# A change to a kernel

A Trainium2 kernel in raw Bass. Each change is traced through the code before it is run; then its result is given, and at the end why.

## The inputs

From the reference program:

~~~python
D_MODEL = 1024
BATCH = 1
SEQ = 256
DEPTH = 2
N_A = DEPTH // 2
N_B = DEPTH - N_A
N_META = 16
A_EXPAND = 128
A_HEADS = D_MODEL // A_EXPAND
A_DV = D_MODEL // A_HEADS
A_CHUNK = 64
B_HEADS = 16
B_HDIM = D_MODEL // B_HEADS
Q_BLOCK = 128
FG_BIAS_INIT = 2.0
D_FF = ((8 * D_MODEL // 3 + 63) // 64) * 64
CONV_W = 3
EPS = 1e-6
N_MIXERS = 2
N_GDN_LAYERS = (DEPTH + N_MIXERS - 1) // N_MIXERS
N_MLA_LAYERS = DEPTH // N_MIXERS
GDN_HEADS = 8
GDN_HEAD_DIM = 128
GDN_KEY_DIM = GDN_HEADS * GDN_HEAD_DIM
GDN_VALUE_DIM = GDN_HEADS * GDN_HEAD_DIM
GDN_CONV = 4
GDN_CHUNK = 64
GDN_IN = 2 * GDN_KEY_DIM + 2 * GDN_VALUE_DIM + 2 * GDN_HEADS
MLA_HEADS = 8
MLA_NOPE = 128
MLA_ROPE = 64
MLA_V = 128
MLA_Q_RANK = 384
MLA_KV_RANK = 256
MLA_IN = MLA_Q_RANK + MLA_KV_RANK + MLA_ROPE
ROPE_THETA = 10000.0
D_FF_2 = ((8 * D_MODEL + 3 * 256 - 1) // (3 * 256)) * 256
N_MOD = 6
_drawn_inputs = setup_inputs
def setup_inputs(seed=0):
    out = dict(first_inputs(seed))
    for name, value in second_inputs(seed + 1).items():
        if name != "x":
            out[name + "_2"] = value
    return out
def setup_inputs(seed=0):
    import zlib
    import numpy as np
    out = dict(_drawn_inputs(seed))
    spreads = {}
    factors = {'ada_b_2': 4.253,
     'norm_mix_g_2': 7.288,
     'norm_ffn_g_2': 5.751,
     'gdn_norm_g_2': 8.0,
     'mla_q_norm_g_2': 8.0,
     'mla_kv_norm_g_2': 8.0,
     'mla_w_uq_2': 2.704}
    for name, (base, spread) in spreads.items():
        noise = np.random.default_rng([zlib.crc32(name.encode()), seed]).standard_normal(out[name].shape)
        drawn = base * np.exp(spread * noise) if base else spread * noise
        out[name] = __import__('jax').numpy.asarray(drawn.astype(out[name].dtype))
    for name, factor in factors.items():
        out[name] = (out[name] * factor).astype(out[name].dtype)
    return out
~~~

## The kernel

This version passes the check below. Parts that the changes do not touch are left out, as marked.

~~~python
from contextlib import ExitStack
import concourse.bass as bass
from concourse import mybir
F32 = mybir.dt.float32
F32R = mybir.dt.float32r
ALU = mybir.AluOpType
ACT = mybir.ActivationFunctionType
AX = mybir.AxisListType
P = 128
D = 1024
KD = D // P
META = 16
# ... lines 13 to 16 left out
FF_TILES = 22
HALF_FF = FF_TILES // 2
# ... lines 19 to 21 left out
SLOTS = 4
LEAD = 3
ITEM = 16 * P
# ... lines 25 to 40 left out
A_ITEMS = [f"a_f{g}" for g in range(4)] + [f"a_{x}{g}" for g in range(4) for x in "qv"] + [f"a_g{g}" for g in range(4)]
MLA_ITEMS = ["mq0", "mq1", "mk0", "mv0", "mq2", "mk1", "mv1"]
STREAM = ([(name, 1, 16) for name in A_ITEMS] + [("a_out", 4, 16), ("up0", 22, 16), ("down0", 16, 11)]
          + [(f"fox_q{g}", 1, 16) for g in range(4)] + [("fox_gate", 1, 8)]
          + [(f"fox_{part}{g}", 1, 16) for g in range(4) for part in "kv"]
          + [("b_out", 4, 16), ("up1", 22, 16), ("down1", 16, 11)]
# ... lines 47 to 50 left out
SOURCE = {"fox_gate": ("fg", 0)} | {f"mq{_g}": ("uq", (_g + 2) % 3) for _g in range(3)}
# ... lines 52 to 57 left out
for _name, _n, _every in (("a_out", 4, 1), ("up0", 22, 4), ("down0", 16, 2), ("up1", 22, 4),
                          ("down1", 16, 2), ("gu0", 22, 2), ("dn0", 1, 1), ("gu1", 8, 2)):
    MOD_HOSTS[_name] = (_at, _every, -(-_n // _every))
    _at += -(-_n // _every)
MOD_ITEMS = 48
# ... lines 63 to 68 stand in the diff
        self.base = 0
    def at(self, n):
        return self.base + n
    def passed(self, n):
        self.base += n
def fused_model(nc, w, params_d, consts_d, hT_d, c_d, pos_d, out_d):
    with ExitStack() as ctx:
        def sbuf(c, name, shape, dt=F32):
            return c.enter_context(nc.sbuf_tensor(name, shape, dt))
# ... lines 78 to 87 left out
        raw = sbuf(ctx, "raw", [P, SLOTS, ITEM])
        w_hi = sbuf(ctx, "w_hi", [P, SLOTS, ITEM], F32R)
# ... lines 90 to 92 left out
        def sig(name):
            if name not in sigs:
                sigs[name] = Signal(ctx, nc, name)
            return sigs[name]
# ... lines 97 to 104 left out
        raw_loaded = [ctx.enter_context(nc.semaphore(f"raw_loaded{s}")) for s in range(SLOTS)]
# ... lines 106 to 109 left out
        starts, at = {}, 0
        for name, n, blocks in STREAM:
            starts[name] = (at, n, blocks)
# ... lines 113 to 115 left out
        def item_of(r):
            for name, (first, n, blocks) in starts.items():
                if first <= r < first + n:
                    if name in SHORT_LAST and r == first + n - 1:
                        blocks = KD
                    return name, first, n, blocks
        def each(eng, lo, hi, body, head=2):
# ... lines 123 to 127 left out
            if turns >= 2:
                with eng.Fori(0, turns) as t:
                    for s in range(SLOTS):
                        body(t * SLOTS + (i + s), s, t + i // SLOTS)
                i += turns * SLOTS
# ... lines 133 to 138 stand in the diff
                sp.wait_ge(lo_split.sem, r - (SLOTS - 1))
            source, at = SOURCE.get(name, (name, 0))
            if name in SHORT_LAST and isinstance(r, int) and r == first + n - 1:
# ... lines 142 to 147 stand in the diff
        mod_loaded = [ctx.enter_context(nc.semaphore(f"mod_loaded{s}")) for s in range(2)]
        mod_used = sig("mod_used")
        mod_made = sig("mod_made")
        def mod_load(sp, room, a, s):
            sp.dma_start(room[:, s, :, :], mod_w[a, :, :].rearrange("p (t k) -> p t k", t=2)).then_inc(mod_loaded[s], 16)
# ... lines 153 to 163 left out
            d = modf[:, at:at + 2] if isinstance(at, int) else modf[:, bass.ds(at, 2)]
            dve.tensor_tensor(d, mod_sum[:, s, :], par("ada_b", at, 2), ALU.add).then_inc(mod_made.sem, 1)
        def short_item(r):
            return isinstance(r, int) and item_of(r)[0] in SHORT_LAST and r == item_of(r)[1] + item_of(r)[2] - 1
        def by_part(s):
# ... lines 169 to 183 stand in the diff
                                  ALU.subtract).then_inc(lo_split.sem, 1)
# ... lines 185 to 193 stand in the diff
            first, n, blocks = starts[name]
            cut = max(first, first + n - LEAD - (name in SHORT_LAST))
            each(eng, first, cut, step, head)
            for r in range(cut, first + n):
                step(r, r % SLOTS, r // SLOTS)
        class Product:
            def __init__(self, name, tiles, k_tiles, x_hi, x_lo, cols, act_out=None, dve_out=None, pool_out=None,
# ... lines 201 to 203 left out
                first, n, blocks = starts[name]
                width = cols[1] - cols[0]
                last_item = first + n - 1 if name in SHORT_LAST else None
                def each_item(eng, step, head):
                    if last_item is None:
                        each(eng, first, first + n, step, head)
                    else:
                        each(eng, first, last_item, step, head)
# ... lines 212 to 222 left out
                ahead = LEAD + SLOTS
# ... lines 224 to 242 left out
                def sync(sp):
                    def step(r, s, turn):
                        if not isinstance(r, int):
                            load(sp, name, r + ahead, (s + ahead) % SLOTS)
                        elif r + ahead < ring_end:
                            load(sp, item_of(r + ahead)[0], r + ahead, (s + ahead) % SLOTS)
# ... lines 249 to 265 left out
                    for r in range(cut, first + n):
                        step(r, r % SLOTS, r // SLOTS)
                def scalar(act):
                    def step(r, s, turn):
                        early = not act_late or isinstance(r, int) and r == first + n - 1
# ... lines 271 to 283 stand in the diff
                        entry.act(act)
                    if work_free:
                        act.wait_ge(mod_used.sem, work_free)
                    if sqrt_next:
                        act.activation(std[:, 0:1], eps_col[:, 0:1], ACT.Sqrt)
                    if resid:
                        resid.act_first(act, first)
                    steps(act, name, step, head)
                def vector(dve):
                    def step(r, s, turn):
                        early = not act_late or isinstance(r, int) and r == first + n - 1
# ... lines 295 to 313 stand in the diff
                        resid.dve_first(dve)
                    steps(dve, name, step, head)
                def gpsimd(pool):
                    if entry and entry.pool:
                        entry.pool(pool)
                    if pool_out:
                        each_item(pool, lambda r, s, turn: pool_out(pool, r - first, (s - first) % SLOTS), head)
                def tensor(pe):
                    def both_tiles(r, s):
                        for k in range(k_tiles):
                            pe.wait_ge(x_ready.sem, x_ready.at(x_step * (k // x_pair + 1) + x_off))
                            for t in range(tiles):
                                o = where(r, s, t)[:, 0:width]
                                b = slice((t * k_tiles + k) * P, (t * k_tiles + k + 1) * P)
                                pe.matmul(o, w_hi[:, s, b], x_hi[:, k, cols[0]:cols[1]], start=k == 0, stop=False)
                                pe.matmul(o, w_hi[:, s, b], x_lo[:, k, cols[0]:cols[1]], start=False, stop=False)
                                last = pe.matmul(o, w_lo[:, s, b], x_hi[:, k, cols[0]:cols[1]], start=False,
                                                 stop=k == k_tiles - 1)
                        return last
                    def step(r, s, turn):
# ... lines 334 to 342 left out
                        k0 = HALF_FF * ((s - first) % 2) if halves else 0
# ... lines 344 to 348 left out
                        for t in range(0 if both else 1 if isinstance(r, int) and r == last_item else tiles):
                            o = where(r, s, t)[:, 0:width]
                            for k in range(opened if isinstance(r, int) and r <= first + 1 else 0, k_tiles):
                                b = slice((t * k_tiles + k) * P, (t * k_tiles + k + 1) * P)
                                xk = k0 + k
                                begin = xk == 0
                                end = xk == (FF_TILES if halves else k_tiles) - 1
                                if entry and isinstance(r, int) and r == first and t == 0:
                                    pe.wait_ge(entry.split.sem, entry.split.at(k + 1))
# ... lines 358 to 364 stand in the diff
                                between(pe, r - first)
                        if both and between:
                            between(pe, 0)
                        last.then_inc(item_done.sem, 1)
                        local = (s - first) % SLOTS
                        j = r - first
                        if sums and halves and local % 2 == 0 and (not isinstance(r, int) or j >= 2):
                            at = turn * (SLOTS // 2) + (s - first - 2) // 2
                            add_up(at, (local // 2 + 1) % 2)
# ... lines 374 to 387 left out
                def opening(pe, i):
                    r, s = first + i, (first + i) % SLOTS
                    pe.wait_ge(lo_split.sem, r + 1)
                    for k in range(opened):
                        pe.wait_ge(x_ready.sem, x_ready.at(x_step * (k + 1)))
                        for t in range(tiles):
                            o = where(r, s, t)[:, 0:width]
                            b = slice((t * k_tiles + k) * P, (t * k_tiles + k + 1) * P)
                            pe.matmul(o, w_hi[:, s, b], x_hi[:, k, cols[0]:cols[1]], start=k == 0, stop=False)
                            pe.matmul(o, w_hi[:, s, b], x_lo[:, k, cols[0]:cols[1]], start=False, stop=False)
                            pe.matmul(o, w_lo[:, s, b], x_hi[:, k, cols[0]:cols[1]], start=False, stop=False)
                self.opening = opening
                def passed():
                    if sums:
                        branch_squared.passed(KD)
                        branch_copied.passed(KD)
                        branch_summed.passed(KD)
                    if entry:
# ... lines 406 to 411 stand in the diff
                self.passed = passed
        one_room = work[:, :, :].rearrange("p k t -> p (k t)")[:, 0:2 * D].rearrange("p (s t k) -> p s t k", s=1, t=2)
        def mod_room(scope, name):
            if name in MOD_HOSTS:
                return sbuf(scope, f"mod_w_{name}", [P, 2 if 2 * MOD_HOSTS[name][1] <= SLOTS and MOD_HOSTS[name][2] > 1 else 1, 2, D])
        def run(*products):
# ... lines 418 to 438 left out
            for p in products:
                p.passed()
# ... lines 441 to 445 left out
        def branch_out(name, tiles, cols, squares, halves):
            width = cols[1] - cols[0]
# ... lines 448 to 466 left out
        def item_ready(eng, name, j):
            eng.wait_ge(item_done.sem, j + (starts[name][0] + 1))
        class Streamed:
            def __init__(self, tag, name, halves, gate, squares, x_hi=None, x_lo=None, scale=None, shift=None):
                tiles = 1 if halves else 2
                added, high, split, squared, gathered, summed, rooted, inverted = (
# ... lines 473 to 487 left out
                def act_first(act, first):
                    if scale is not None:
                        act.wait_ge(item_done.sem, first)
                        d = shift.unsqueeze(2).broadcast_to([P, KD, 2])
                        act.activation(x_hi[:, :, SEQ:SEQ + 2], d, ACT.Copy).then_inc(high.sem, 1)
                def dve_first(dve):
                    if scale is not None:
                        dve.wait_ge(high.sem, high.at(1))
                        d = shift.unsqueeze(2).broadcast_to([P, KD, 2])
                        dve.tensor_tensor(x_lo[:, :, SEQ:SEQ + 2], d, x_hi[:, :, SEQ:SEQ + 2].bitcast(F32),
                                          ALU.subtract).then_inc(split.sem, 1)
# ... lines 499 to 508 left out
                def act_out(act, j, s, where):
                    if halves and s % 2 == 0:
                        return
                    for t, at, slot in places(j, s):
# ... lines 513 to 515 left out
                        if scale is not None:
                            act.activation(row(x_hi, at, 0, SEQ), row(h, at, META, T1), ACT.Copy,
                                           scale=col(scale, at)).then_inc(high.sem, 1)
                        act.activation(squares[:, slot, 0:SEQ], row(h, at, META, T1), ACT.Square).then_inc(squared.sem, 1)
                def dve_late(dve, j, s, where):
                    if scale is None or halves and s % 2 == 0:
                        return
                    for t, at, _ in places(j, s):
                        dve.wait_ge(high.sem, high.at(at + 2))
                        dve.scalar_tensor_tensor(row(x_lo, at, 0, SEQ), row(h, at, META, T1), col(scale, at),
                                                 row(x_hi, at, 0, SEQ).bitcast(F32), ALU.mult,
                                                 ALU.subtract).then_inc(split.sem, 1)
# ... lines 528 to 552 left out
            def passed(self):
                for s_, n_ in self.counts:
                    s_.passed(n_)
        class NormEntry:
# ... lines 557 to 654 left out
            def passed(self):
                for s_, n_ in self.counts:
                    s_.passed(n_)
        class HeadNormEntry:
            def __init__(self, o, n, width, gain, gate, x_hi, x_lo, head_sq):
                names = ("head_squared", "head_summed", "head_logged", "head_rstd", "head_gated", "head_normed", "x_high",
                         "x_split")
                squared, summed, logged, ready, gated, normed, high, x_split = map(sig, names)
                self.split = x_split
                self.counts = [(s_, n) for s_ in (squared, summed, logged, ready, gated, normed, high, x_split)]
                def act(act):
                    def high_part(k):
                        act.wait_ge(normed.sem, normed.at(k + 1))
                        act.activation(x_hi[:, k, 0:width], work[:, k, 0:width], ACT.Copy).then_inc(high.sem, 1)
# ... lines 669 to 689 left out
                def dve(dve):
                    def low(k):
                        dve.wait_ge(high.sem, high.at(k + 1))
                        dve.tensor_tensor(x_lo[:, k, 0:width], work[:, k, 0:width], x_hi[:, k, 0:width].bitcast(F32),
                                          ALU.subtract).then_inc(x_split.sem, 1)
# ... lines 695 to 706 left out
            def passed(self):
                for s_, n_ in self.counts:
                    s_.passed(n_)
# ... lines 710 to 722 left out
        def up_product(layer, x_hi, x_lo, a_hi, a_lo, cols, up, conv, phase, entry):
# ... lines 724 to 729 left out
            tapped, conved, silued, multiplied, high, halved = (sig("tapped"), sig("conved"), sig("silued"),
# ... lines 731 to 733 left out
            is_last = lambda j: isinstance(j, int) and j == n - 1
            both_taps = lambda tap: conv_last[:, layer * 3 + tap:layer * 3 + tap + 1]
            def act_out(act, j, s, where):
# ... lines 737 to 745 left out
                for t, dst in ((0, gate), (1, value)):
                    act.activation(dst[:, s % 2, :], where(t)[:, lead:width_in], ACT.Copy,
                                   scale=par("conv", j + ((layer * 3 + 2) * 2 + t) * FF_TILES)).then_inc(tapped.sem, 1)
            def dve_out(dve, j, s, where):
                if not conv:
                    return
                for tap in (1, 0):
# ... lines 753 to 763 left out
                    for t, dst in ((0, gate), (1, value)):
# ... lines 765 to 769 left out
                        last = dve.scalar_tensor_tensor(
                            d, where(t)[:, lead + skip - back:width_in - back],
                            par("conv", j + ((layer * 3 + tap) * 2 + t) * FF_TILES), d, ALU.mult, ALU.add)
                        last.then_inc(conved.sem, 1)
            def act_late(act, j, s, where):
                if conv:
                    act.wait_ge(conved.sem, conved.at(j * 4 + (2 if is_last(j) else 3)))
                if not isinstance(j, int) or j >= 2:
                    act.wait_ge(multiplied.sem, multiplied.at(j - 1))
                if is_last(j):
                    act.activation(value[0:HALF_P, s % 2, :], gate[HALF_P:P, s % 2, :], ACT.Copy).then_inc(silued.sem, 1)
                    act.activation(act_s[0:HALF_P, s % 2, :], gate[0:HALF_P, s % 2, :], ACT.Silu).then_inc(silued.sem, 1)
# ... lines 782 to 784 left out
            def dve_late(dve, j, s, where):
                dve.wait_ge(silued.sem, silued.at(j + (2 if is_last(j) else 1)))
                if is_last(j):
                    dve.wait_ge(halved.sem, halved.at(j - 1))
                    dve.tensor_tensor(prod[0:HALF_P, s % 2, :], act_s[0:HALF_P, s % 2, :], value[0:HALF_P, s % 2, :],
                                      ALU.mult).then_inc(multiplied.sem, 1)
                    return
                if conv:
                    dve.wait_ge(conved.sem, conved.at(j * 4 + 4))
                if not isinstance(j, int) or j >= 2:
                    dve.wait_ge(halved.sem, halved.at(j - 1))
                src = value[:, s % 2, :] if conv else where(1)[:, 0:width]
# ... lines 797 to 802 stand in the diff
                pool.wait_ge(high.sem, high.at(j + 1))
                pool.tensor_tensor(lo, prod[:, s % 2, :], hi.bitcast(F32), ALU.subtract).then_inc(halved.sem, 1)
            prod = sbuf(phase, f"prod_{up}", [P, 2, width])
            def dve_conv(dve, j, s, where):
                dve_out(dve, j, s, where)
                dve.wait_ge(conved.sem, conved.at(j * 4 + (2 if is_last(j) else 4)))
                dve.sem_inc(item_out.sem, 1)
            return Product(up, 2, KD, x_hi, x_lo, cols, act_out=act_out, dve_out=dve_conv, pool_out=pool_out,
                           act_late=act_late, dve_late=dve_late, entry=entry, x_ready=entry.split, opens_both=True, room=one_room,
                           room_ready=(entry.split, KD),
                           signals=(("tapped", 2 * n - 1), ("conved", 4 * n - 2), ("silued", n + 1), ("multiplied", n),
                                    ("a_high", n), ("a_split", n)))
        def gated_product(name, x_hi, x_lo, a_hi, a_lo, phase, root, room_free):
# ... lines 816 to 818 left out
            prod = sbuf(phase, f"prod_{name}", [P, 2, SEQ])
            z_made, silued, multiplied, high, halved = (sig(x) for x in ("z_made", "silued", "multiplied", "a_high",
# ... lines 821 to 837 left out
            def dve_late(dve, j, s, where):
                dve.wait_ge(silued.sem, silued.at(j + 1))
                if not isinstance(j, int) or j >= 2:
                    dve.wait_ge(halved.sem, halved.at(j - 1))
# ... lines 842 to 844 left out
            def pool_out(pool, j, s):
# ... lines 846 to 848 left out
                pool.tensor_copy(hi, prod[:, s % 2, :]).then_inc(high.sem, 1)
                pool.wait_ge(high.sem, high.at(j + 1))
                pool.tensor_tensor(lo, prod[:, s % 2, :], hi.bitcast(F32), ALU.subtract).then_inc(halved.sem, 1)
# ... lines 852 to 861 left out
        def streamed_down(down, a_hi, a_lo, resid, squares, room=None):
# ... lines 863 to 865 left out
        class Hgrn:
            def __init__(self, scope, x_hi, x_lo, q, f, v, g):
# ... lines 868 to 909 left out
                def tile_ready(eng, event):
                    if event[2] % 2:
                        eng.wait_ge(item_done.sem, ring_of(event) + 1)
                    else:
                        eng.wait_ge(half_done.sem, half_done.at(turn[event] // 2 + 1))
                def bank_of(event):
                    return bank[turn[event] % (4 if turn[event] < KD else 2)]
                def tile_taken(eng, event):
                    eng.wait_ge(copied_out.sem, copied_out.at(turn[event] + 1))
                def sync(sp):
                    sp.dma_start(params[:, :], params_d).then_inc(params_in.sem, 16)
                    source, at = SOURCE[A_ITEMS[0]]
                    for i in range(4):
                        sp.dma_start(h[:, 2 * i:2 * i + 2, :], hT_d[:, 2 * i:2 * i + 2, :]).then_inc(h_in[i], 16)
                        if i == 0:
                            sp.dma_start(raw[:, 0, 0:half_item], w[source][at, :, 0:half_item]).then_inc(open_in.sem, 16)
                    sp.dma_start(raw[:, 0, half_item:ITEM], w[source][at, :, half_item:ITEM]).then_inc(raw_loaded[0], 16)
# ... lines 927 to 1016 left out
                def vector(dve):
# ... lines 1018 to 1023 left out
                    def head(i):
# ... lines 1025 to 1055 left out
                        if i < HEADS:
# ... lines 1057 to 1062 left out
                            dve.tensor_tensor(f[:, i, 0:META], b[:, y, META - 1:META].broadcast_to([P, META]),
                                              b[:, y, 0:META], ALU.subtract).then_inc(diffed.sem, 1)
                            chunked = b[:, y, META:T1].rearrange("p (c t) -> p c t", t=64)
                            dve.tensor_tensor(f[:, i, META:T1].rearrange("p (c t) -> p c t", t=64),
                                              chunked[:, :, 63:64].broadcast_to([P, n_chunks, 64]), chunked,
                                              ALU.subtract).then_inc(diffed.sem, 1)
                    def low_part(k_):
                        dve.wait_ge(x_high.sem, x_high.at(k_ + 1))
                        dve.scalar_tensor_tensor(x_lo[:, k_, :], h[:, k_, :], gain(k_), x_hi[:, k_, :].bitcast(F32), ALU.mult,
                                                 ALU.subtract).then_inc(x_split.sem, 1)
# ... lines 1073 to 1083 left out
                    dve.tensor_tensor(lb[:, 1, :], l0, lb[:, 0, :], ALU.subtract).then_inc(lb_max.sem, 1)
                    dve.tensor_tensor(lb[:, 2, :], l1, lb[:, 0, :], ALU.subtract).then_inc(lb_max.sem, 1)
# ... lines 1086 to 1097 left out
                    dve.tensor_tensor(w_lo[:, 0, 0:half_item], raw[:, 0, 0:half_item], w_hi[:, 0, 0:half_item].bitcast(F32),
                                      ALU.subtract).then_inc(open_lo.sem, 1)
# ... lines 1100 to 1103 left out
                    dve.tensor_tensor(w_lo[:, 0, half_item:ITEM], raw[:, 0, half_item:ITEM],
                                      w_hi[:, 0, half_item:ITEM].bitcast(F32), ALU.subtract).then_inc(lo_split.sem, 1)
# ... lines 1106 to 1131 left out
                def scalar(act):
# ... lines 1133 to 1173 left out
                    act.activation(w_hi[:, 0, 0:half_item], raw[:, 0, 0:half_item], ACT.Copy).then_inc(open_hi.sem, 1)
# ... lines 1175 to 1178 left out
                    act.wait_ge(raw_loaded[0], 16)
                    act.activation(w_hi[:, 0, half_item:ITEM], raw[:, 0, half_item:ITEM], ACT.Copy).then_inc(hi_split.sem, 1)
# ... lines 1181 to 1211 left out
                def gpsimd(pool):
# ... lines 1213 to 1223 left out
                    for side in range(2):
                        rows = slice(HALF_P * side, HALF_P * side + HALF_P)
                        taps = par("conv", 0, 6 * 2 * FF_TILES).rearrange("p (x h j) -> p x h j", x=6, h=2)
                        pool.wait_ge(cleared.sem, cleared.at(side + 1))
                        pool.tensor_copy(conv_last[rows, :],
                                         taps[0:HALF_P, :, side, FF_TILES - 1]).then_inc(cleared.sem, 1)
                def passed():
                    for s_, n_ in ((ones_set, 1), (eps_set, 1), (open_in, 16), (open_hi, 1), (open_lo, 1), (x_high, KD),
                                   (x_split, KD), (squared, KD // 2), (late_squared, KD // 2), (pairs_added, 1), (sum_made, 1), (std_made, 1), (rstd_made, 1),
                                   (gated, HEADS), (lb_max, 3), (cleared, 3), (lb_exp, 1), (lb_done, 4), (half_done, len(turn) // 2),
                                   (copied_out, len(turn)), (f_made, HEADS), (k_made, HEADS), (logged, HEADS),
                                   (summed, HEADS), (exped, 2 * HEADS), (q_in, HEADS), (k_in_made, HEADS),
                                   (diffed, 2 * HEADS), (diff_exped, HEADS), (k_out_made, HEADS), (kept, HEADS),
                                   (turned, HEADS), (copied, HEADS), (masked, HEADS), (ds_done, HEADS),
                                   (stated, n_chunks * HEADS), (o_done, HEADS), (o_out, HEADS), (silued, 5)):
                        s_.passed(n_)
# ... lines 1240 to 1251 left out
        def ffn_layer(layer, cols, gain, up, down, residual, conv, shift=None):
            width = cols[1] - cols[0] - (CONV_LEAD if conv and cols[0] else 0)
            out = (cols[1] - width, cols[1])
            with ExitStack() as phase:
                a_hi = sbuf(phase, f"a_hi_{up}", [P, FF_TILES, width], F32R)
# ... lines 1257 to 1266 left out
        class Fox:
            def __init__(self, scope, inner, heads):
# ... lines 1269 to 1271 left out
                cols = offs[-1] + T1
# ... lines 1273 to 1287 left out
                high = sbuf(scope, "fox_high", [P, 2, T1], F32R)
# ... lines 1289 to 1343 left out
                def tile_ready(eng, event):
                    if event in halves:
                        eng.wait_ge(half_done.sem, half_done.at(halves[event] + 1))
                    else:
                        eng.wait_ge(item_done.sem, closing[event] + 1)
                def tile_taken(eng, event):
                    if event in split_at:
                        eng.wait_ge(made_low.sem, made_low.at(split_at[event] + 1))
                    else:
                        eng.wait_ge(copied_out.sem, copied_out.at(copies[event] + 1))
# ... lines 1354 to 1358 left out
                def tensor(pe):
# ... lines 1360 to 1364 left out
                    def product_tile(event):
# ... lines 1366 to 1370 left out
                        for k in range(KD):
                            b = slice((t * KD + k) * P, (t * KD + k + 1) * P)
                            if event == tile("q", 0):
                                pe.wait_ge(entry.split.sem, entry.split.at(k + 1))
# ... lines 1375 to 1453 left out
                def vector(dve):
# ... lines 1455 to 1477 left out
                    def gate_rows():
# ... lines 1479 to 1481 left out
                        dve.scalar_tensor_tensor(gates[:, 1, :], gates[:, 1, :], 0.0, gates[:, 0, :], ALU.min,
                                                 ALU.subtract).then_inc(c_step.sem, 1)
# ... lines 1484 to 1491 left out
                        dve.scalar_tensor_tensor(c_rows[32:32 + FOX_HEADS, :], gates[:, 2, :], -1.0,
                                                 c_rows[0:FOX_HEADS, :].bitcast(F32), ALU.mult,
                                                 ALU.subtract).then_inc(c_step.sem, 1)
                    entry.dve(dve)
                    dve.wait_ge(entry.split.sem, entry.split.at(KD))
                    split_lo(dve, first + LEAD, (first + LEAD) % SLOTS, 0, starts[names[LEAD]][2])
                    to_split, weaving = [], False
                    for event in order:
# ... lines 1500 to 1522 left out
                        if kind == "resplit":
                            for k in range(KD):
                                dve.wait_ge(kv_high.sem, kv_high.at(k + 1))
                                dve.tensor_tensor(x_lo[:, k, :], work[:, k, :], x_hi[:, k, :].bitcast(F32),
                                                  ALU.subtract).then_inc(kv_split.sem, 1)
# ... lines 1528 to 1613 left out
                def gpsimd(pool):
# ... lines 1615 to 1627 left out
                    def split_o(t):
# ... lines 1629 to 1631 left out
                        pool.tensor_tensor(heads[:, t, 1, :], o_part[:, t % 2, :], heads[:, t, 0, :].bitcast(F32),
                                           ALU.subtract).then_inc(o_split.sem, 1)
# ... lines 1634 to 1649 left out
                def passed():
                    entry.passed()
                    for s_, n_ in ((half_done, len(halves)), (copied_out, len(copies)), (made_high, 2 * KD),
                                   (made_low, 2 * KD), (stacked, 12 * KD), (kv_made, KD), (x_read, KD - 1), (kv_high, KD),
                                   (kv_split, KD), (a_step, 3), (c_step, 4), (mask_made, 4), (ones_set, 1), (scored, n_heads),
                                   (maxed, nt * n_heads), (exped, nt * n_heads), (scaled, nt * n_heads),
                                   (added, nt * n_heads), (inverted, nt * n_heads), (p_turned, n_heads),
                                   (pt_copied, n_heads), (pv_done, n_heads), (o_out, n_heads // 2),
                                   (o_split, n_heads)):
                        s_.passed(n_)
                self.sync, self.scalar, self.vector, self.gpsimd, self.tensor = sync, scalar, vector, gpsimd, tensor
                self.passed = passed
        class Gdn:
            def __init__(self, scope, qkvg, both, entry, x_hi, x_lo):
# ... lines 1664 to 1700 left out
                high, o_split = sig("tile_high"), sig("mixed_split")
# ... lines 1702 to 1715 left out
                def at(pos, kind, *args):
                    plan.append((round(pos, 3), len(plan), kind, args))
# ... lines 1718 to 1783 left out
                def tile_ready(eng, x, m):
                    if closes(x, m):
                        eng.wait_ge(item_done.sem, item_of_tile(x, m) + 1)
                    else:
                        eng.wait_ge(half_done.sem, half_done.at((turn[x, m] - 1) // 2 + 1))
                def tile_taken(eng, x, m):
                    if x == "ab":
                        eng.wait_ge(d_step.sem, d_step.at(1))
                    elif x == "g":
                        eng.wait_ge(g_made.sem, g_made.at(m + 1))
                    else:
                        eng.wait_ge(conved.sem, conved.at(3 * conv_at[x, m] + 3))
                def left(t, s, side):
                    return t.rearrange("p u (b two s) -> p (u b) two s", two=2, s=s)[:, :, side, :]
                def wait_a(eng, u, l):
                    eng.wait_ge(a_done.sem, a_done.at(nth["a", (u, l)] + 1))
                def wait_b(eng, u, l):
                    eng.wait_ge(b_done.sem, b_done.at(nth["b", (u, l)] + 1))
# ... lines 1802 to 1804 left out
                def tensor(pe):
                    def product_half(x, m, half):
# ... lines 1807 to 1814 left out
                        for k_ in range(KD // 2 * half, KD // 2 * (half + 1)):
                            w_ = slice((t * KD + k_) * P, (t * KD + k_ + 1) * P)
                            if i == 0:
                                pe.wait_ge(entry.split.sem, entry.split.at(k_ + 1))
# ... lines 1819 to 1961 left out
                def vector(dve):
# ... lines 1963 to 2001 left out
                    def take_tok():
# ... lines 2003 to 2006 left out
                        dve.tensor_tensor(lean[:, :, :], tok[:, :, R:R + H], tok[:, :, G:G + H],
                                          ALU.subtract).then_inc(tok_made.sem, 1)
# ... lines 2009 to 2034 left out
                    def update(u, l):
# ... lines 2036 to 2038 left out
                        side = int(l == levels - 1)
                        d = left((TT if side else T)[:, 4 * u:4 * u + 4, :], s, side)
                        dve.tensor_tensor(d, d, o, ALU.subtract).then_inc(t_new.sem, 1)
# ... lines 2042 to 2061 left out
                    def split_x(u):
                        n = slice(2 * u, 2 * u + 2)
                        dve.wait_ge(high.sem, high.at(u + 1))
                        dve.tensor_tensor(x_lo[:, n, :], k[:, n, :], x_hi[:, n, :].bitcast(F32),
                                          ALU.subtract).then_inc(o_split.sem, 1)
                    def low_part(r, half):
# ... lines 2068 to 2070 left out
                        if half:
                            dve.wait_ge(lo_half.sem, lo_half.at(r - LEAD - first + 1))
# ... lines 2073 to 2084 left out
                def scalar(act):
# ... lines 2086 to 2180 left out
                    def split_x(u):
# ... lines 2182 to 2184 left out
                        act.activation(x_hi[:, n, :], k[:, n, :], ACT.Copy).then_inc(high.sem, 1)
# ... lines 2186 to 2227 left out
                def passed():
                    entry.passed()
                    n_b = groups * (levels - 1)
                    for s_, n_ in ((half_done, 2 * H), (tapped, 3 * H), (conved, 9 * H), (g_made, H), (silued, 3 * H),
                                   (k_sq, H), (ss_done, H), (a_step, 8), (d_step, 9), (p_step, 5), (rows_turned, 1),
                                   (tok_made, 3), (spread, H), (arg_made, 2 * H), (k_turned, H), (kb_made, H), (decayed, H),
                                   (kt_out, 3 * H), (paired, H), (lt_made, H), (tt_first, 2 * groups), (t_turned, groups),
                                   (t_first, groups), (lo_made, n_b), (a_done, n_b), (lot_out, n_b), (b_done, n_b),
                                   (t_new, n_b), (tt_turned, n_b - groups), (tt_out, n_b - groups), (v_turned, H), (vt_out, 2 * H), (aq_done, H),
                                   (attned, H), (q_dec, H), (r1, groups), (r1_out, 2 * groups), (r2, groups),
                                   (r2_out, groups), (r3, groups), (r3_out, groups), (o_done, groups), (o_out, 2 * groups),
                                   (q_sq, groups), (o_summed, groups), (logged, groups), (ready, groups), (gated, H), (g_silued, 1),
                                   (normed, groups), (high, groups), (o_split, groups), (lo_half, len(names))):
                        s_.passed(n_)
                self.sync, self.scalar, self.vector, self.gpsimd, self.tensor = sync, scalar, vector, gpsimd, tensor
                self.passed = passed
        class Mla:
            def __init__(self, scope, angles, positions, z, xq_hi, xq_lo, o_hi, o_lo, squares):
# ... lines 2246 to 2272 left out
                weighed, high, split = sig("kv_made"), sig("kv_high"), sig("kv_split")
# ... lines 2274 to 2351 left out
                def turn_angles(dve):
# ... lines 2353 to 2356 left out
                    top = 3.1415925
# ... lines 2358 to 2573 left out
                def passed():
                    for s_, n_ in ((pos_in, 16), (angled, 11), (sined_, 2), (z_made, 6), (l_made, 6), (squared, 5), (summed, 5),
                                   (rooted, 2), (inverted, 2), (weighed, 5), (high, 5), (split, 5), (unit_done, 7),
                                   (unit_out, 14), (rotated, 5), (sined, 5), (cosined, 5), (rope_summed, 5), (scored, H),
                                   (added, 2 * H), (maxed, 2 * H), (exped, 2 * H), (sum_inverted, H), (scaled, 2 * H),
                                   (p_turned, H), (pt_copied, H), (pv_done, H), (o_high, H), (o_split, H)):
                        s_.passed(n_)
# ... lines 2581 to 2608 left out
        with ExitStack() as scope:
            z_hi, z_lo = (sbuf(scope, n, [P, KD, SEQ + 2], F32R) for n in ("z_hi", "z_lo"))
            squares = sbuf(scope, "residual_sq", [P, 2, SEQ])
            with ExitStack() as phase:
                a_hi, a_lo = (sbuf(phase, n, [P, FF_TILES, SEQ], F32R) for n in ("a_hi_gu0", "a_lo_gu0"))
# ... lines 2614 to 2633 left out
            a_hi, a_lo = (sbuf(scope, n, [P, FF_TILES, SEQ], F32R) for n in ("a_hi_gu1", "a_lo_gu1"))
# ... lines 2635 to 2639 left out
            class Final:
                def __init__(self):
                    made, stored = sig("x_made"), sig("stored")
# ... lines 2643 to 2716 left out
    def put(name, v, at=0):
# ... lines 2718 to 2783 left out
~~~

## The check

Each version is built for the chip and then run in the instruction-level simulator with its race detector on. The run must end, and the outputs must be finite and agree with the reference within bounds. A version can fail by a data race, a semaphore race, a deadlock, NaN or inf, wrong values, a read of memory that it has not written, or a refusal by the build. The simulator fills memory that was never written with NaN and refuses most reads of bytes that still belong to an earlier tile.

## Change 1, to the kernel above

~~~diff
--- before.py
+++ after.py
@@ -63,6 +63,8 @@
 assert _at == MOD_ITEMS
 SHORT_LAST = ("up0", "up1")
 HALF_P = P // 2
+TWIN_ROWS = ("down0", "down1")
+TWIN_BLOCK = (HALF_FF - 1) * P
 class Signal:
     def __init__(self, ctx, nc, name):
         self.sem = ctx.enter_context(nc.semaphore(name))
@@ -133,6 +135,9 @@
             while i < hi:
                 body(i, i % SLOTS, i // SLOTS)
                 i += 1
+        twins_loaded = sig("twins_loaded")
+        def has_twins(name, s):
+            return name in TWIN_ROWS and (s - starts[name][0]) % 2 == 1
         def load(sp, name, r, s):
             first, n, blocks = starts[name]
             if not isinstance(r, int) or r >= SLOTS:
@@ -142,6 +147,12 @@
                 narrow = w[source][r - first, :, :].rearrange("p (b c) -> p b c", c=P)[:, :, 0:HALF_P]
                 sp.dma_start(raw[:, s, 0:KD * P].rearrange("p (b c) -> p b c", c=HALF_P),
                              narrow).then_inc(raw_loaded[s], 16)
+                return
+            if has_twins(name, s):
+                sp.dma_start(raw[:, s, 0:TWIN_BLOCK], w[source][r - first + at, :, 0:TWIN_BLOCK]).then_inc(raw_loaded[s], 16)
+                for side in range(2):
+                    sp.dma_start(raw[HALF_P * side:HALF_P * side + HALF_P, s, TWIN_BLOCK:TWIN_BLOCK + P],
+                                 w[source][r - first + at, 0:HALF_P, TWIN_BLOCK:TWIN_BLOCK + P]).then_inc(twins_loaded.sem, 16)
                 return
             sp.dma_start(raw[:, s, 0:blocks * P], w[source][r - first + at, :, :]).then_inc(raw_loaded[s], 16)
         mod_w = w["ada"]
@@ -169,15 +180,18 @@
             return raw[:, s, 0:KD * P].rearrange("p (t k c) -> p k t c", t=2, k=KD)
         def by_block(w_, s):
             return w_[:, s, 0:KD * P].rearrange("p (k t c) -> p k t c", k=KD, t=2)
-        def split_hi(act, r, s, turn, blocks):
+        def split_hi(act, r, s, turn, blocks, name=None):
             act.wait_ge(raw_loaded[s], (turn + 1) * 16)
+            name = item_of(r)[0] if isinstance(r, int) else name
+            if has_twins(name, s):
+                act.wait_ge(twins_loaded.sem, turn * 64 + twins_loaded.at(16 * (s - starts[name][0] + 1)))
             if not isinstance(r, int) or r >= SLOTS:
                 act.wait_ge(item_done.sem, r - (SLOTS - 1))
             if short_item(r):
                 act.activation(by_block(w_hi, s), by_part(s), ACT.Copy).then_inc(hi_split.sem, 1)
                 return
             act.activation(w_hi[:, s, 0:blocks * P], raw[:, s, 0:blocks * P], ACT.Copy).then_inc(hi_split.sem, 1)
-        def split_lo(dve, r, s, turn, blocks):
+        def split_lo(dve, r, s, turn, blocks, name=None):
             dve.wait_ge(hi_split.sem, r + 1)
             if short_item(r):
                 dve.tensor_tensor(by_block(w_lo, s), by_part(s), by_block(w_hi, s).bitcast(F32),
@@ -185,9 +199,9 @@
                 return
             dve.tensor_tensor(w_lo[:, s, 0:blocks * P], raw[:, s, 0:blocks * P],
                               w_hi[:, s, 0:blocks * P].bitcast(F32), ALU.subtract).then_inc(lo_split.sem, 1)
-        def split_ahead(eng, split, r, s, turn, last, blocks):
+        def split_ahead(eng, split, r, s, turn, last, blocks, name):
             if not isinstance(r, int):
-                split(eng, r + LEAD, (s + LEAD) % SLOTS, turn + (s + LEAD) // SLOTS, blocks)
+                split(eng, r + LEAD, (s + LEAD) % SLOTS, turn + (s + LEAD) // SLOTS, blocks, name)
             elif r + LEAD < ring_end:
                 split(eng, r + LEAD, (s + LEAD) % SLOTS, turn + (s + LEAD) // SLOTS, item_of(r + LEAD)[3])
         def steps(eng, name, step, head=2):
@@ -271,13 +285,13 @@
                         if resid and isinstance(r, int) and r == first + n - 1:
                             early = False
                         if early:
-                            split_ahead(act, split_hi, r, s, turn, first + n, blocks)
+                            split_ahead(act, split_hi, r, s, turn, first + n, blocks, name)
                         if root and isinstance(r, int) and r == first:
                             root.act_root(act)
                         if act_out:
                             act_out(act, r - first, (s - first) % SLOTS, lambda t: where(r, s, t))
                         if not early:
-                            split_ahead(act, split_hi, r, s, turn, first + n, blocks)
+                            split_ahead(act, split_hi, r, s, turn, first + n, blocks, name)
                         if act_late:
                             act_late(act, r - first, (s - first) % SLOTS, lambda t: where(r, s, t))
                     if entry:
@@ -295,19 +309,19 @@
                         if resid and isinstance(r, int) and r == first + n - 1:
                             early = False
                         if early:
-                            split_ahead(dve, split_lo, r, s, turn, first + n, blocks)
+                            split_ahead(dve, split_lo, r, s, turn, first + n, blocks, name)
                         if root and isinstance(r, int) and r == first:
                             root.dve_root(dve)
                         if dve_out:
                             dve_out(dve, r - first, (s - first) % SLOTS, lambda t: where(r, s, t))
                         if not early and not resid:
-                            split_ahead(dve, split_lo, r, s, turn, first + n, blocks)
+                            split_ahead(dve, split_lo, r, s, turn, first + n, blocks, name)
                         if hosting(r, s):
                             mod_column(dve, room, *mod_at(s, turn))
                         if dve_late:
                             dve_late(dve, r - first, (s - first) % SLOTS, lambda t: where(r, s, t))
                         if not early and resid:
-                            split_ahead(dve, split_lo, r, s, turn, first + n, blocks)
+                            split_ahead(dve, split_lo, r, s, turn, first + n, blocks, name)
                     if entry:
                         entry.dve(dve)
                     if resid:
@@ -358,7 +372,8 @@
                                 if x_ready and isinstance(r, int) and r <= first + 1:
                                     pe.wait_ge(x_ready.sem, x_ready.at(x_step * (xk // x_pair + 1) + x_off))
                                 pe.matmul(o, w_hi[:, s, b], x_hi[:, xk, cols[0]:cols[1]], start=begin, stop=False)
-                                pe.matmul(o, w_hi[:, s, b], x_lo[:, xk, cols[0]:cols[1]], start=False, stop=False)
+                                if xk < FF_TILES - 1 or name not in TWIN_ROWS:
+                                    pe.matmul(o, w_hi[:, s, b], x_lo[:, xk, cols[0]:cols[1]], start=False, stop=False)
                                 last = pe.matmul(o, w_lo[:, s, b], x_hi[:, xk, cols[0]:cols[1]], start=False,
                                                  stop=end)
                             if between and t == 0:
@@ -406,6 +421,8 @@
                         entry.passed()
                     if resid:
                         resid.passed()
+                    if name in TWIN_ROWS:
+                        twins_loaded.passed(16 * n)
                     for name_, count in signals:
                         sig(name_).passed(count)
                 self.sync, self.scalar, self.vector, self.gpsimd, self.tensor = sync, scalar, vector, gpsimd, tensor
@@ -797,6 +814,12 @@
                 dve.tensor_tensor(prod[:, s % 2, :], act_s[:, s % 2, :], src, ALU.mult).then_inc(multiplied.sem, 1)
             def pool_out(pool, j, s):
                 pool.wait_ge(multiplied.sem, multiplied.at(j + 1))
+                if is_last(j):
+                    top, made = a_hi[0:HALF_P, j, :], prod[0:HALF_P, s % 2, :]
+                    pool.tensor_copy(top, made).then_inc(high.sem, 1)
+                    pool.wait_ge(high.sem, high.at(j + 1))
+                    pool.tensor_tensor(a_hi[HALF_P:P, j, :], made, top.bitcast(F32), ALU.subtract).then_inc(halved.sem, 1)
+                    return
                 hi = a_hi[:, j, :] if isinstance(j, int) else a_hi[:, bass.ds(j, 1), :]
                 lo = a_lo[:, j, :] if isinstance(j, int) else a_lo[:, bass.ds(j, 1), :]
                 pool.tensor_copy(hi, prod[:, s % 2, :]).then_inc(high.sem, 1)
~~~

### Trace

1. Hunks in order.
   - Constants: `TWIN_ROWS`, and `TWIN_BLOCK = (11 - 1) * 128 = 1280`.
   - New semaphore `twins_loaded`, and `has_twins(name, s)`, a parity test.
   - `load`: an odd down item becomes three DMAs. One covers columns 0:1280 and counts on `raw_loaded[s]`. Two cover columns 1280:1408, one for partitions 0:64 and one for 64:128, both from source rows 0:64 and both counting on `twins_loaded`.
   - `split_hi`: takes `name` and waits on `twins_loaded`. `split_lo` takes `name`.
   - `split_ahead` and its five calls pass `name`.
   - Tensor step: for the down products the `x_lo` matmul is dropped at `xk == 21`.
   - `passed`: `twins_loaded.passed(16 * n)`.
   - `pool_out` in `up_product`: at the last `j`, the high part goes to `a_hi[0:64, 21]` and the low part to `a_hi[64:128, 21]`, while `a_lo[:, 21]` is not written.

2. Arithmetic of the twin block. `D_FF = ((8192 // 3 + 63) // 64) * 64 = 2752`, which is 21.5 tiles, so tile 21 has 64 real rows. With w rows 0:64 doubled, `w_hi` times `a_hi[:, 21]` gives w_hi·hi + w_hi·lo. The `w_lo` product gives w_lo·hi + w_lo·lo, and the last term is a tiny and correct addition. The dropped matmul is thus replaced. Is tile 21 always in the odd item? `k0 = HALF_FF * ((s - first) % 2)` gives 11 for odd items, and block 10 there is `xk = 21` at columns 1280:1408. That matches `TWIN_BLOCK`.

3. Parity. Ring positions: A_ITEMS has 4 + 8 + 4 = 16 items, `a_out` ends at 20, `up0` at 42, so `down0` starts at 42. It ends at 58; fox_q 62, gate 63, kv 71, `b_out` 75, `up1` 97, so `down1` starts at 97. SLOTS is 4, so the parity of s equals that of r. For down0 the twin items are r = 43, 45, ..., 57; for down1 they are 98, 100, ..., 112. Python's `%` is nonnegative for negative differences, so the parity test holds.

4. Symbolic turns. In `each`, r = 4·turn + s. The wait is `turn * 64 + base + 16 * (s - first + 1)` = base + 16·(r - first + 1). First trip r = 43: turn 10, s 3, so 640 + 16·(3 - 42 + 1) = 32. Middle r = 49: 128. Last r = 57: 256. Increments per twin item are 32, and eight items give 256. `passed` adds 16·16 = 256, so down1's base is 256; its first wait, r = 98 (turn 24, s 2), is 256 + 1536 + 16·(2 - 97 + 1) = 288. Totals agree, so no count is unreachable.

5. Names at product boundaries. For integer r, `item_of(r)` picks the name, so `up0`'s last steps split down0 items with the right one. Symbolic r stays below `cut = first + n - LEAD`, so r + 3 is in the same product and the passed `name` is right. Calls without a name use integers or a name of None, and `None in TWIN_ROWS` is false.

6. Pool writes. `tensor_copy` writes `a_hi[0:64, 21]`, then a wait on `high`, then `tensor_tensor` reads partitions 0:64 and writes 64:128. Both inputs are SBUF and start at the same partition. The output start is shifted by 64, as in the printed `pool.tensor_copy(conv_last[rows, :], taps[0:HALF_P, ...])`. `prod[0:64]` is written by `dve_late` before `multiplied`. Both counts, `high` and `halved`, still rise once. Who reads `a_lo[:, 21]`? Only the dropped matmul in the printed step. A down opening, if there is one, lies partly in omitted lines; its printed loop starts at k = 0 and uses `opened` tiles.

7. Does the down product see `a_hi[64:128, 21]` finished? Item 43 waits `x_ready` for `xk // x_pair + 1` on its own blocks. Which signal that is lies in left-out lines. The low part increments the same `a_split` once, as before.

8. Raw slot reuse. All three DMAs follow the wait `lo_split >= r - 3`, so the old contents are consumed. The region 0:1408 is fully covered: 1280 columns plus both halves of the last 128.

9. Now the meaning of the `twins_loaded` wait while several DMAs are in flight. Old loads count on `raw_loaded[s]`, one semaphore per slot. A slot's next load needs the split of its previous item, so only one load at a time counts on each. `twins_loaded` is one semaphore for all slots. Can item 45's twins be in flight before item 43's wait is met?
   - Load 43 (slot 3) waits `lo_split >= 40`.
   - Load 45 (slot 1) waits `lo_split >= 42`, that is, items 0 to 41 split.
   - Act's split of item 43 comes after that of 42 and waits `twins_loaded >= 32`.
   
   Nothing in load 45 needs item 43 to be split or landed. Sync issues loads 43, 44 and 45 with no wait for item 43 between them.

10. Increments by hand. Load 43 gives side 0 = 16 and side 1 = 16; load 45 gives another 16 + 16. Act waits for 32. Side 0 of item 43 (16), part of side 1's increments and some of item 45's can make 32 while side 1 of item 43 is still landing. Does issue on one queue order them? The Trainium skill's DMA page says completion is not FIFO per issuing engine, and that two in-flight DMAs sharing a semaphore can fill each other's count, so one semaphore per in-flight slot is needed. The engine shares can mix, since each DMA posts up to 16 separate increments.

11. Does another wait close it? `raw_loaded[3] >= (turn + 1) * 16` covers only the first DMA of item 43, a different transfer. `item_done >= r - 3 = 40` concerns the tensor engine. Neither orders load 45 after the twins of 43. The same overlap recurs at 45 with 47, through 57, and for down1 at 98 with 100.

12. Weighing. Layout, counts, parity, bases and coverage hold. The fault is that the wait at 32 (and 64, 96, ...) on `twins_loaded` can be met by a later item's increments. It is structural, since the ring always permits two twin items in flight. The consequent early read of `raw[64:128, s, 1280:1408]` would be a data race, but the ambiguous semaphore wait is its cause and is the likely first report. The forecast is a semaphore race.

Verdict before the run: it fails with a semaphore race (chance of passing: 10 in 100).

### Result

The version failed with a semaphore race.

~~~text
SemaphoreRace: Activation (I-2730) waits for semaphore $108 twins_loaded >= 32, which can be met by SP (I-2394) (incremented it to 16), SP (I-2395) (incremented it to 32) and also by SP (I-2402) (incremented it to 48), SP (I-2403) (incremented it to 64): on hardware the wait may pass after either.
~~~

## Trying a fix

Steps 9 to 11 found this: `twins_loaded >= 32` is item 43's wait, I-2394 and I-2395 its two sides, I-2402 and I-2403 (48, 64) item 45's. The repair must separate items in flight together; alternating two semaphores suffices, as load 47 already waits for split 43.

~~~diff
--- before.py
+++ after.py
@@ -136,5 +136,7 @@
                 body(i, i % SLOTS, i // SLOTS)
                 i += 1
-        twins_loaded = sig("twins_loaded")
+        twins_loaded = [sig(f"twins_loaded{i}") for i in range(2)]
+        def twins_of(name, s):
+            return twins_loaded[(s - starts[name][0]) % SLOTS // 2]
         def has_twins(name, s):
             return name in TWIN_ROWS and (s - starts[name][0]) % 2 == 1
@@ -153,5 +155,5 @@
                 for side in range(2):
                     sp.dma_start(raw[HALF_P * side:HALF_P * side + HALF_P, s, TWIN_BLOCK:TWIN_BLOCK + P],
-                                 w[source][r - first + at, 0:HALF_P, TWIN_BLOCK:TWIN_BLOCK + P]).then_inc(twins_loaded.sem, 16)
+                                 w[source][r - first + at, 0:HALF_P, TWIN_BLOCK:TWIN_BLOCK + P]).then_inc(twins_of(name, s).sem, 16)
                 return
             sp.dma_start(raw[:, s, 0:blocks * P], w[source][r - first + at, :, :]).then_inc(raw_loaded[s], 16)
@@ -185,5 +187,6 @@
             name = item_of(r)[0] if isinstance(r, int) else name
             if has_twins(name, s):
-                act.wait_ge(twins_loaded.sem, turn * 64 + twins_loaded.at(16 * (s - starts[name][0] + 1)))
+                twins = twins_of(name, s)
+                act.wait_ge(twins.sem, turn * 32 + twins.at(32 * ((s - starts[name][0]) // SLOTS + 1)))
             if not isinstance(r, int) or r >= SLOTS:
                 act.wait_ge(item_done.sem, r - (SLOTS - 1))
@@ -423,5 +426,6 @@
                         resid.passed()
                     if name in TWIN_ROWS:
-                        twins_loaded.passed(16 * n)
+                        for twins in twins_loaded:
+                            twins.passed(8 * n)
                     for name_, count in signals:
                         sig(name_).passed(count)
~~~

Items 43 and 45 now count apart. Load 47 reuses item 43's semaphore only after `lo_split >= 44`, hence after item 43's wait. The counts are 32 for items 43 and 45, 128 for 55 and 57, and 160 for 98 and 100, matching `passed(8 * n)`. One more semaphore is needed. The main remaining risk is a second fault that the race hid, likely in a left-out reader of `a_lo[:, 21]` or in the partition-shifted Pool write. Chance of passing: 84 in 100.

The patched version passed the check.

The run confirms that the patched counts are reachable and that no race is left under this check; the patched version was not run on a chip. It cures the fault: items in flight together count apart, and the twin rows and the dropped matmul stay. It costs one more semaphore and adds no wait. The second fault that the forecast feared, which it placed partly in left-out lines, did not show.

## Why change 1 failed

The rule is in the Trainium skill's DMA page: completion is not FIFO per issuing engine, and in-flight DMAs that share a semaphore can fill each other's count. Before the change every DMA of the function `load` counted on `raw_loaded[s]`, and the wait on `lo_split` kept two loads of one slot apart. A chip would be harmed: the twin block of an item in `raw` could be read before both of its sides had landed. The two sides of one item may share a semaphore, since the full 32 is awaited.

The trace in hindsight. Steps 9 and 10 decided it, and both hold. Step 7 left the `x_ready` signal of the down products, and step 6 a possible opening, on left-out lines; the pass of the patched version, which keeps the twin rows and the dropped matmul, showed no fault from either in the simulator. The early data read of step 12 was not reported; the message names only the semaphore. No second fault was named.

To carry over. When a change adds DMAs to a ring of slots and counts them on one semaphore, check whether the next such load can be issued both before the earlier item's wait has passed and before the increments which that wait counts have all arrived. If it can, its partial increments can fill that wait, even from the same issuing queue.
